# A change to a kernel

A Trainium2 kernel in Tile. Each change is traced through the code before it is run; then its result is given, and at the end why.

## The inputs

From the reference program:

~~~python
D_MODEL = 1024
BATCH = 1
SEQ = 1024
DEPTH = 1
DEC_BATCH = 1
DEC_SEQ = 1024
PAST_LEN = 128
GRID_W = 64
GLA_HEADS = 4
GLA_DK = 64
GLA_DV = 128
GLA_KEY = GLA_HEADS * GLA_DK
GLA_VAL = GLA_HEADS * GLA_DV
GLA_RANK = 16
GLA_TAU = 16.0
GLA_CHUNK = 64
POOL_GROUPS = 4
POOL_GC = 64
POOL_WIDTH = POOL_GROUPS * POOL_GC
POOL_WINDOWS = (2, 4, 8, 16)
NA_HEADS = 4
NA_HD = 64
NA_WIDTH = NA_HEADS * NA_HD
NA_WIN_R = 8
NA_WIN_C = 16
N_BRANCH = 3
D_FF = -(-8 * D_MODEL // (3 * 256)) * 256
DEEPNORM_ALPHA = (2 * DEPTH) ** 0.25
DEEPNORM_BETA = (8 * DEPTH) ** -0.25
LN_EPS = 1e-5
RMS_EPS = 1e-6
IN_SIZES = (GLA_KEY, GLA_KEY, GLA_VAL, GLA_VAL, 2 * GLA_RANK, POOL_WIDTH, 3 * NA_WIDTH, N_BRANCH * D_MODEL)
D_IN = sum(IN_SIZES)
IN_OFFSETS = [int(v) for v in np.cumsum(IN_SIZES)[:-1]]
kernel_name = 'hybrid_gla_pool_natten_encoder'
_first_inputs = setup_inputs
_narrow_inputs = setup_inputs
~~~

The reference program's inputs, by name, type and shape:

~~~text
x_prompt: float32 [1, 1024, 1024]
x_sample: float32 [1, 1024, 1024]
w_in: float32 [1, 1024, 5664]
gla_up_f: float32 [1, 16, 256]
gla_up_b: float32 [1, 16, 256]
gla_bias_f: float32 [1, 256]
gla_bias_b: float32 [1, 256]
gla_norm: float32 [1, 128]
pool_w: float32 [1, 4, 64, 64]
pool_scale: float32 [1, 256]
na_rpb: float32 [1, 4, 15, 31]
w_br_a: float32 [1, 512, 1024]
w_br_b: float32 [1, 256, 1024]
w_br_c: float32 [1, 256, 1024]
w_out: float32 [1, 1024, 1024]
ln1_g: float32 [1, 1024]
ln1_b: float32 [1, 1024]
w_gate: float32 [1, 1024, 2816]
w_up: float32 [1, 1024, 2816]
w_down: float32 [1, 2816, 1024]
ln2_g: float32 [1, 1024]
ln2_b: float32 [1, 1024]
~~~

## The kernel

This version passes the check below. Parts that the changes do not touch are left out, as marked.

~~~python
from collections import deque
import numpy as np
import concourse.bass as bass
import concourse.tile as tile
from concourse import mybir
F32 = mybir.dt.float32
F32R = mybir.dt.float32r
U32 = mybir.dt.uint32
AF = mybir.ActivationFunctionType
ALU = mybir.AluOpType
PSUM = bass.MemoryType.PSUM
DRAM = bass.MemoryType.DRAM
T = 1024
D = 1024
NK = 8
# ... lines 16 to 22 left out
MM512 = 0.227
# ... lines 24 to 30 left out
        self.hi, self.lo = hi, lo
class Side:
    def __init__(self):
        self.q = deque()
        self.after = deque()
        self.credit = 0.0
        self.rate = 0.0
    def flush(self):
        while self.after:
            self.after.popleft()[1]()
    def attach(self, steps, over_us):
# ... lines 42 to 47 stand in the diff
        while self.credit >= 1.0 and self.q:
            self.credit -= 1.0
            self.flush()
            self.q.popleft()()
    def drain(self):
        self.flush()
# ... lines 54 to 59 stand in the diff
        self.const, self.pgp, self.small, self.ps, self.dram = pools
        self.side = Side()
        self.order = []
        self.raws = []
        self.n_dma = 0
        self.n_prep = 0
        self.n_split = 0
        self.n_done = 0
        self.chunks = []
        self.pre = []
        self.outs = []
        self.nraw = NRAW
        self.kept = {}
    def page(self, name, dt=F32):
        return self.pgp.tile([128, 512], dt, tag="pg", name=name)
# ... lines 75 to 83 left out
    def split_psum(self, ps, hi, lo):
        self.nc.scalar.copy(hi, ps)
        self.nc.vector.tensor_tensor(out=lo, in0=ps, in1=hi, op=ALU.subtract)
    def unit(self, src, shape):
        _, a, b = shape
        per = max(1, 512 // b)
        raws = []
        for a0 in range(0, a, per):
            n = min(per, a - a0)
            for b0 in range(0, b, 512):
                w = min(512, b - b0)
                if isinstance(src, list):
# ... lines 96 to 101 left out
    def quartet_units(self, key, src):
# ... lines 103 to 105 left out
        if key in self.kept:
            d = self.kept[key]
            whole = {1: blocks[1, 1], 2: blocks[2, 1], 3: blocks[2, 2]}
            for j, i in enumerate(self.SUMS):
                whole[i] = d[:, j, :].rearrange("p (a b) -> p a b", a=n)
            return {i: dict(raws=[raw(whole[i])], one=True) for i in whole}
        d = self.keep(key)
# ... lines 113 to 116 left out
    def keep(self, key):
        self.kept[key] = self.dram.tile([128, 4, 512], F32, tag="t" + "_".join(map(str, key)), name="t" + "_".join(map(str, key)), bufs=1)
        return self.kept[key]
    def sum_steps(self, items):
        nc = self.nc
        steps, nop = [], lambda: None
        for j, (key, src) in enumerate(items):
            d, B = self.keep(key), {}
# ... lines 125 to 130 left out
            def sums(out, x, y, B=B, e=e):
                e.tensor_tensor(out=B[out], in0=B[x], in1=B[y], op=ALU.subtract)
            def store(B=B, d=d):
                for j, x in enumerate(((1, 1), (2, 2), (1, 2), (2, 1))):
                    nc.sync.dma_start(out=d[:, j, :], in_=B.pop(x))
            steps += [load, nop, nop, lambda f=sums: f((1, 1), (1, 2), (1, 1)), lambda f=sums: f((1, 2), (2, 2), (1, 2)),
                      lambda f=sums: f((2, 2), (2, 2), (1, 1)), lambda f=sums: f((2, 1), (2, 1), (2, 2)), nop, store]
# ... lines 138 to 140 left out
        for src, c0, n in r["src"]:
            self.nc.sync.dma_start(out=raw[:, :, c0:c0 + n], in_=src)
        r["raw"] = raw
    def split(self, src, shape=None, of=None):
        hi, lo = self.page("wh", F32R), self.page("wl", F32R)
        if shape is not None:
            n = shape * src.shape[2]
            hi, lo = (x[:, 0:n].rearrange("p (a b) -> p a b", a=shape) for x in (hi, lo))
        self.nc.scalar.copy(hi, src)
        self.side.after.append((of, lambda: self.nc.vector.tensor_tensor(out=lo, in0=src, in1=hi, op=ALU.subtract)))
        return hi, lo
    def prepare(self, u):
# ... lines 153 to 157 left out
        def comb(name, x, y):
            p = self.page("wt").rearrange("p (a b) -> p a b", a=a)
            self.nc.gpsimd.tensor_tensor(out=p, in0=x, in1=y, op=ALU.subtract)
# ... lines 161 to 195 left out
    def chunk(self, us, fn, units=(), ahead=AHEAD):
        self.chunks.append(dict(us=us, fn=fn, units=list(units), ahead=ahead))
    def hook(self, fn):
        self.chunk(0.0, fn)
    def run(self):
        order = []
        t = 0.0
        seen = set()
        for c in self.chunks:
            c["t"] = t
            for u in c["units"]:
                if id(u) not in seen:
                    seen.add(id(u))
                    u["t"] = t - u.get("lead", 0.0)
                    order.append(u)
            t += c["us"]
        order.sort(key=lambda u: u["t"])
        self.order = order
        known = {}
        for u in order:
# ... lines 216 to 222 left out
        for c in self.chunks:
            if c["us"]:
                self.side.flush()
                self.advance(c["t"] + c["us"] + c["ahead"])
                if any(u is x for u, _ in self.side.after for x in c["units"]):
                    self.side.flush()
            c["fn"]()
    def advance(self, upto):
        order = self.order
        while self.n_split < len(order) and order[self.n_split]["t"] <= upto:
            u = order[self.n_split]
# ... lines 234 to 238 left out
            while self.n_done < self.n_dma and not self.raws[self.n_done]["users"]:
                self.n_done += 1
        n = self.n_split
        while n < len(order) and order[n]["t"] <= upto + PREP:
# ... lines 243 to 245 left out
    def advance_prep(self, n):
        while self.n_prep < n:
            u = self.order[self.n_prep]
# ... lines 249 to 256 left out
    def fetch(self, n):
        while self.n_dma < n:
# ... lines 259 to 262 left out
    def const_gla(self):
# ... lines 264 to 269 left out
        for i, n in enumerate("fb"):
# ... lines 271 to 281 left out
        def fin():
            nc.scalar.copy(self.up, raw3)
            for p in (32, 96):
                sl = slice(p, p + 32)
                nc.vector.tensor_tensor(out=self.up[sl], in0=raw3[sl], in1=self.up[sl], op=ALU.subtract)
# ... lines 287 to 300 left out
    def const_misc(self):
# ... lines 302 to 305 left out
        for i, ws in enumerate(((2, 4), (8, 16))):
            for g, wd in enumerate(ws):
# ... lines 308 to 346 left out
            def f():
                b = self.bank("s")
                g = self.G[pr][hf][:, j0:j0 + 7, :]
                nc.tensor.matmul(b[:, 0:280], mt[:, 128:256], g.rearrange("p j c -> p (j c)"), start=True, stop=True)
                nc.vector.tensor_copy(g, b[:, 0:280].rearrange("p (j c) -> p j c", j=7))
                bc = lambda x: x.rearrange("p (o c) -> p o c", o=1).to_broadcast([128, 7, 40])
                nc.vector.copy_predicated(g, bc(outm[:, 40 * hf:40 * hf + 40]), bc(mt[:, 0:40]))
            return f
        return [mask] + [fin(0, hf, j0) for hf in range(2) for j0 in (0, 7)], [fin(1, hf, j0) for hf in range(2) for j0 in (0, 7)]
    def xload(self, s, half, st, hs=(0, 1)):
        for h in hs:
            for t in range(4 * half, 4 * half + 4):
                p = self.page("xs")
                self.nc.sync.dma_start(out=p, in_=self.xs[s][0, t * 128:(t + 1) * 128, h * 512:(h + 1) * 512])
                st[t, h] = p
    def xt_steps(self, S, half, st):
        def step(k):
            def f():
                b = self.bank("s")
                for i in range(4):
                    src = st[4 * half + i, k // 4][:, (k % 4) * 128:(k % 4) * 128 + 128]
                    self.nc.tensor.transpose(b[:, i * 128:(i + 1) * 128], src, self.ident)
                hi, lo = self.page("xTh", F32R), self.page("xTl", F32R)
                self.split_psum(b, hi, lo)
                S.xT[k][half] = Pair(hi, lo)
                return b
            return f
        steps = [step(k) for k in range(NK)]
        if half == 0:
            def whole(k):
                def f():
                    p = S.xT[k][0]
                    S.xf[k] = self.page("xf")
                    self.nc.gpsimd.tensor_tensor(out=S.xf[k], in0=p.hi, in1=p.lo, op=ALU.add)
                return f
            return steps, [whole(k) for k in (0, 4, 1, 5, 2, 6, 3, 7)]
        def two(k):
            def f():
# ... lines 385 to 423 stand in the diff
        return p.hi[:, c:c + 128], p.lo[:, c:c + 128]
    def w_cols(self, name, c0, n, k0=0, nk=NK):
        return self.ins[name][0, k0 * 128:(k0 + nk) * 128, c0:c0 + n].rearrange("(k p) c -> p k c", p=128)
    def fm_product(self, b, u, xT, th, last=True):
        for k in range(NK):
            p = xT[k][th]
            self.mm3(b, self.w(u, k, 0, 128), (p.hi, p.lo), k == 0, k == NK - 1)
            if k == 3 or (last and k == 7):
                self.side.tick(12 * MM512)
    def fm_unit(self, S, c0, evac):
        u = self.unit(self.w_cols("w_in", c0, 128), [128, NK, 128])
        for th in range(2):
            def f(th=th):
                b = self.bank("m")
                self.fm_product(b, u, S.xT, th, False)
                evac(b, th)
                self.side.tick(12 * MM512)
            self.chunk(24 * MM512, f, [u])
    def tm_block(self, S, c0, evac):
        us = [self.unit(self.w_cols("w_in", c0, 256, 4 * i, 4), [128, 4, 256]) for i in range(2)]
        def part(tp):
            def f():
                b = self.bank("m")
                for t in (2 * tp, 2 * tp + 1):
                    o = b[:, (t % 2) * 256:(t % 2) * 256 + 256]
                    for k in range(NK):
                        self.mm3(o, self.xt(S, k, t), self.w(us[k // 4], k % 4, 0, 256), k == 0, k == NK - 1)
                    if t % 2 == 0:
                        self.side.tick(12 * MM512)
                evac(b, tp)
                self.side.tick(12 * MM512)
            return f
        for tp in range(4):
            self.chunk(24 * MM512, part(tp), us)
    def cv_lr(self, S, first):
        nc = self.nc
        S.lrT = [None, None]
        S.cv = self.dram.tile([T, 256], F32, tag="cv", name="cv")
        banks = {}
        ks = ((0, 3), (3, 3), (6, 2))
# ... lines 464 to 471 stand in the diff
                u = self.unit([(src[:, O_CV:O_CV + 256].rearrange("(k p) c -> p k c", p=128), 0, 256),
                               (src[:, O_LR:O_LR + 32].rearrange("(k p) c -> p k c", p=128), 256, 32)], [128, n, 288])
                for j in range(2):
                    def f(i=i, j=j, k0=k0, n=n, u=u, hf=hf):
                        for t in (4 * hf + 2 * j, 4 * hf + 2 * j + 1):
                            if i == 0:
                                banks[t] = self.bank("m")
                            for kk in range(n):
                                k = k0 + kk
                                self.mm3(banks[t][:, 0:288], self.xt(S, k, t), self.w(u, kk, 0, 288), k == 0, k == NK - 1)
                            if i == 2:
                                self.cv_evac(S, banks.pop(t), t)
                        self.side.tick(2 * n * 3 * 0.123)
                    self.chunk(2 * n * 3 * 0.123, f, [u], 2.5)
    def cv_evac(self, S, b, t):
# ... lines 487 to 492 left out
        src = b[:, 256:288].rearrange("p (d r) -> p d r", d=2)
        nc.vector.tensor_copy(lr[:, :, 0:16], src)
        nc.vector.tensor_copy(lr[:, :, 32:48], src)
        nc.vector.tensor_tensor(out=lr[:, :, 16:32], in0=src, in1=lr[:, :, 0:16], op=ALU.subtract)
        if t % 2 == 0:
            S.cvs = self.page("cvs")
        nc.scalar.copy(S.cvs[:, (t % 2) * 256:(t % 2) * 256 + 256], b[:, 0:256])
# ... lines 500 to 502 left out
        if t % 4 == 3:
            lrp = S.lrp
            def step():
                b2 = self.bank("s")
                for i in range(4):
                    sl = slice(i * 128, i * 128 + 128)
                    nc.tensor.transpose(b2[:, sl], lrp[:, sl].bitcast(F32), self.ident)
                if h == 0:
                    S.lrT[0] = self.page("lrT", F32R)
                    S.lrT[1] = self.page("lrT", F32R)
                    nc.vector.memset(S.lrT[0][64:128, 0:1].bitcast(F32), 0.0)
                nc.scalar.copy(S.lrT[h][0:64, :], b2[0:64, :])
                nc.vector.tensor_copy(S.lrT[h][64:128, 1:512], b2[64:128, 0:511])
                if h == 0:
                    nc.vector.tensor_copy(S.lrT[1][64:128, 0:1], b2[64:128, 511:512])
            S.lr_steps.append(step)
    def z_steps(self, S, h):
        nc = self.nc
        st = {}
# ... lines 522 to 538 left out
        def z4(th):
            def f():
                a, t = st["a"][th], st["t"][th]
                v = self.page("zv")
                st.setdefault("v", []).append(v)
                v4 = v.rearrange("p (j l) -> p j l", j=4)
                nc.gpsimd.memset(v4[:, :, 63:64], 0.0)
                for j in range(4):
                    o = j * 128
                    nc.vector.tensor_tensor_scan(out=v[:, o + 64:o + 128], data0=a[:, o + 64:o + 128],
                                                 data1=t[:, o + 64:o + 128], initial=0.0, op0=ALU.add, op1=ALU.subtract)
                    r = slice(o + 63, o if o else 0, -1)
                    nc.vector.tensor_tensor_scan(out=self.rev(v, o, o + 63), data0=self.rev(t, o + 1, o + 64),
                                                 data1=self.rev(a, o + 1, o + 64), initial=0.0, op0=ALU.add, op1=ALU.subtract)
            return f
        def z5():
            c = self.tiny([128, 8], "zc")
            e = self.tiny([128, 8], "ze")
            for th in range(2):
                a, t, v = (x[th].rearrange("p (j l) -> p j l", j=4) for x in (st["a"], st["t"], st["v"]))
                cs = c[:, 4 * th:4 * th + 4].rearrange("p (j l) -> p j l", l=1)
                nc.vector.tensor_tensor(out=cs, in0=a[:, :, 0:1], in1=t[:, :, 0:1], op=ALU.subtract)
                nc.vector.tensor_tensor(out=cs, in0=cs, in1=v[:, :, 0:1], op=ALU.subtract)
# ... lines 562 to 575 left out
            st.clear()
        return [z1, z2, z3, z4(0), z4(1), z5]
    def rev(self, t, a, b):
        base = t[:, a:b]
        ap = [list(x) for x in base.ap]
# ... lines 581 to 602 left out
    def v_evac(self, S, pr):
        def f(b, tp):
            p = self.page("v")
            self.nc.scalar.copy(p, b)
            S.v[pr].append(p)
# ... lines 608 to 610 left out
        def f(b, tp):
            t = self.page("ogt")
            nc.scalar.activation(t, b, AF.Tanh, scale=0.5)
            nc.vector.scalar_tensor_tensor(out=t, in0=t, scalar=1.0, in1=b, op0=ALU.add, op1=ALU.mult)
            t4 = t.rearrange("p (i c) -> p i c", c=128)
            g = self.gn.rearrange("p (o c) -> p o c", o=1).to_broadcast([128, 4, 128])
            nc.gpsimd.tensor_tensor(out=t4, in0=t4, in1=g, op=ALU.mult)
            S.og[pr].append(t)
        return f
    def gla_steps(self, S, h):
        nc = self.nc
        pr, hi_ = h // 2, h % 2
        st = {}
# ... lines 624 to 626 left out
        def g1(b_):
            def f():
                b = self.bank("s")
                for j in range(4 * b_, 4 * b_ + 4):
                    nc.tensor.transpose(b[:, (j % 4) * 128:(j % 4) * 128 + 128], blk(S.k[h], j), self.ident)
                p = self.page("kt")
                nc.scalar.copy(p, b)
                st.setdefault("kt", []).append(p)
# ... lines 635 to 668 left out
            def f():
                bf = self.bank("s")
                bb = self.bank("s")
                for j in range(4 * b_, 4 * b_ + 4):
                    sl = slice((j % 4) * 128, (j % 4) * 128 + 128)
                    nc.tensor.matmul(bb[:, sl], blk(S.k[h], j)[64:128], blk(S.q[h], j)[64:128], start=True, stop=True)
                    nc.tensor.matmul(bf[:, sl], blk(S.k[h], j)[0:64], blk(S.q[h], j)[0:64], start=True, stop=True)
                a = self.page("at")
                v3 = lambda x: x.rearrange("p (j l) -> p j l", j=4)
                bc = lambda x: x.rearrange("p (o l) -> p o l", o=1).to_broadcast([128, 4, 128])
                nc.vector.tensor_tensor(out=v3(a), in0=v3(bb), in1=bc(self.w2), op=ALU.mult)
                nc.vector.copy_predicated(v3(a), bc(self.lt), v3(bf))
                st[("a", b_)] = a
            return f
        def g5(b_):
            def f():
                b = self.bank("s")
                a = st.pop(("a", b_))
                for j in range(4 * b_, 4 * b_ + 4):
                    sl = slice((j % 4) * 128, (j % 4) * 128 + 128)
                    nc.tensor.matmul(b[:, sl], a[:, sl], vv(j), start=True, stop=False)
                    nc.tensor.matmul(b[:, sl], blk(S.q[h], j), blk(st["s"], j), start=False, stop=True)
                ss = self.tiny([128, 4], "ss")
                y = self.page("y")
                for i in range(4):
                    sl = slice(i * 128, i * 128 + 128)
                    nc.scalar.activation(y[:, sl], b[:, sl], AF.Square, accum_out=ss[:, i:i + 1])
                nc.gpsimd.tensor_scalar(out=ss, in0=ss, scalar1=1.0 / 128, scalar2=RMS_EPS, op0=ALU.mult, op1=ALU.add)
                nc.gpsimd.tensor_tensor(out=ss, in0=ss, in1=self.mhalf[:, 0:4], op=ALU.pow)
                st[("o", b_)] = (b, ss, y)
            return f
        def g6(b_):
            def f():
                b, ss, y = st.pop(("o", b_))
                for i in range(4):
                    sl = slice(i * 128, i * 128 + 128)
                    nc.vector.scalar_tensor_tensor(out=y[:, sl], in0=b[:, sl], scalar=ss[:, i:i + 1], in1=og(4 * b_ + i),
                                                   op0=ALU.mult, op1=ALU.mult)
                S.ya_tok[h].append(y)
                if b_ == 1:
                    st.clear()
                    S.q[h] = S.k[h] = None
                    if hi_ == 1:
                        S.v[pr] = S.og[pr] = None
            return f
        return [g1(0), g1(1), g2(0), g2(1), g4(0), g3, g4(1), g5(0), g5(1), g6(0), g6(1)]
    def gla_y_steps(self, S):
        nc = self.nc
        S.ya = [[None, None] for _ in range(4)]
# ... lines 718 to 720 left out
                def f(h=h, th=th):
                    b = self.bank("s")
                    y = S.ya_tok[h][th]
                    for i in range(4):
                        sl = slice(i * 128, i * 128 + 128)
                        nc.tensor.transpose(b[:, sl], y[:, sl], self.ident)
                    S.ya_tok[h][th] = None
                    hi, lo = self.page("yah", F32R), self.page("yal", F32R)
                    self.split_psum(b, hi, lo)
                    S.ya[h][th] = Pair(hi, lo)
                steps.append(f)
        return steps
    def pin_evac(self, S, i):
        nc = self.nc
        def f(b, th):
            if th == 0:
                S.pseg[i] = [self.page("pseg") for _ in range(4)]
                nc.gpsimd.memset(S.pseg[i][0][:, 0:8], 0.0)
                nc.gpsimd.memset(S.pseg[i][3][:, 264:272], 0.0)
            t0 = 512 * th
            for g in range(4):
                lo, hi = max(256 * g - 8, t0), min(256 * g + 264, t0 + 512)
                if lo < hi:
                    c = lo - (256 * g - 8)
                    nc.scalar.copy(S.pseg[i][g][:, c:c + hi - lo], b[:, lo - t0:hi - t0])
        return f
    def pool_steps(self, S):
        nc = self.nc
        steps = []
        S.yb = [[None, None] for _ in range(2)]
        L = 272
        dm = {}
        for i in range(2):
            for g in range(4):
                def f(i=i, g=g):
# ... lines 756 to 773 left out
                    for s, t in src:
                        nc.vector.scalar_tensor_tensor(out=d[s, o:o + 256], in0=t[s, 8:264], scalar=self.rw[s, i:i + 1],
                                                       in1=p[s, 8:264], op0=ALU.mult, op1=ALU.subtract)
                        for edge, c, r in ((0, 8, 0), (3, 256, 8)):
                            if g == edge:
                                e = d[s, o + c - 8:o + c]
                                nc.vector.tensor_tensor(out=e, in0=t[s, c:c + 8], in1=self.rc[s, i, r:r + 8], op=ALU.mult)
                                nc.vector.tensor_tensor(out=e, in0=e, in1=p[s, c:c + 8], op=ALU.subtract)
                steps.append(f)
            for th in range(2):
                def f2(i=i, th=th):
# ... lines 785 to 789 left out
                    nc.vector.scalar_tensor_tensor(out=lo, in0=b, scalar=sc, in1=hi, op0=ALU.mult, op1=ALU.subtract)
# ... lines 791 to 794 left out
        def f(b, th):
            p = self.page("cq")
            self.nc.scalar.activation(p, b, AF.Copy, scale=-0.125)
            S.cq[pr].append(p)
        return f
    def ck_evac(self, S, pr):
        def f(b, th):
            hi, lo = self.page("ckh", F32R), self.page("ckl", F32R)
            self.split_psum(b, hi, lo)
            S.ck[pr].append(Pair(hi, lo))
# ... lines 805 to 807 left out
        S.cvh = []
# ... lines 809 to 813 left out
    def na_steps(self, S, pr):
        nc = self.nc
        st = {}
        S.yc[pr] = [None, None]
# ... lines 818 to 820 left out
        def load():
            slot, pages = 0, []
            st["v"] = {}
            for hf in range(2):
                for starts in ((0, 3, 6, 9), (12,), (2, 5, 8, 11), (4, 7, 10), (14,)):
                    n, keys = len(starts), 120 if starts[0] < 14 else 80
                    done = 0
                    while done < n:
# ... lines 829 to 840 left out
        def prep(g):
# ... lines 842 to 845 left out
            for i in range(2):
# ... lines 847 to 852 left out
                nc.gpsimd.tensor_tensor(out=lo, in0=x, in1=hi, op=ALU.subtract)
# ... lines 854 to 879 left out
        def transp(g):
            s = st.pop(("p", g))
            last = 120 if rows[g // 2] == 9 else 80
            b = self.bank("s")
            for i, n in enumerate((120, 120, last)):
                nc.tensor.transpose(b[0:n, i * 128:i * 128 + 128], s[:, i * 120:i * 120 + n], self.ident)
            p = self.page("pt")
            if last == 120:
                nc.scalar.copy(p[0:120, 0:384], b[0:120, 0:384])
            else:
                nc.scalar.copy(p[0:120, 0:256], b[0:120, 0:256])
                nc.scalar.copy(p[0:80, 256:384], b[0:80, 256:384])
            st["pt", g] = p
        def pv(g):
# ... lines 894 to 898 left out
            last = 120 if rows[rp] == 9 else 80
            for i, n in enumerate((120, 120, last)):
# ... lines 901 to 912 left out
            if g == 15:
                st.clear()
                S.cq[pr] = S.ck[pr] = None
        def step(g):
            def f():
                if g < 16:
                    score(g)
                    if g + 2 < 16:
                        prep(g + 2)
                if 0 <= g - 2 < 16:
                    transp(g - 2)
                if 0 <= g - 3 < 16:
                    pv(g - 3)
            return f
        return load, [lambda: (prep(0), prep(1))] + [step(g) for g in range(19)]
    def gates(self, S, brs):
# ... lines 929 to 936 left out
        def out(Q, c, src, b):
            p = self.page("gt") if b else src
            nc.scalar.activation(p, src, AF.Tanh, scale=0.5)
            self.side.after.append((None, lambda: nc.sync.dma_start(out=Q["d"][:, c % 10 - 1, c // 10 - 1, :], in_=p)))
# ... lines 941 to 944 left out
        def product(Q, i):
            def f():
                b, start = self.strassen_banks(Q, i)
                wh, wl = Q["ops"][i]["op"]
                for k in range(4):
                    self.mm3(b, (wh[:, k, :], wl[:, k, :]), S.gop[i][k], start and k == 0, k == 3, skip_group_check=True)
                    if k == 1:
                        self.side.tick(6 * MM512)
                Q["ops"][i].pop("op")
                if i == 1:
                    Q["s1"] = self.copy_out(b, "s1")
                elif i == 2:
                    add(Q, 11, "s1", Q.pop("Z"))
# ... lines 958 to 967 left out
                self.side.tick(6 * MM512)
            return f
        order = [(q, i) for i in (1, 2, 6, 5, 7, 4, 3) for q in (0, 1)]
        order += [x for x in self.product_order(len(qs)) if x not in order]
        for n, i in order:
            self.chunk(12 * MM512, product(qs[n], i), [qs[n]["ops"][i]], 5.0)
# ... lines 974 to 980 left out
        S.gt[br, f_, th] = t
# ... lines 982 to 1003 left out
            def f():
                g = self.bank("m")
                self.fm_product(g, ug, S.xT, th, False)
                m = self.page("gt")
                nc.scalar.activation(m, g, AF.Tanh, scale=0.5)
                self.side.tick(12 * MM512)
                gated(m, uc[f_], S.yc, th)
                S.m[f_][th] = m
                if (f_, th) == (NK - 1, 1):
                    S.yc = None
                    S.xT = [[None, None] for _ in range(NK)]
            self.chunk(30 * MM512, f, [ug, uc[f_][0]])
        def b(n, f_, th):
            def f():
                if n + 1 < len(tiles):
                    self.gate_load(S, 1, *tiles[n + 1])
                t, m = S.gt.pop((1, f_, th)), S.m[f_][th]
                gated(t, ub[f_], S.yb, th)
                nc.vector.tensor_tensor(out=m, in0=m, in1=t, op=ALU.add)
                if n == len(tiles) - 1:
                    S.yb = None
# ... lines 1025 to 1042 left out
            def f(n=n, f_=f_, th=th):
                if n + ahead < len(tiles):
                    self.gate_load(S, 0, *tiles[n + ahead])
                y = self.branch_product(ua[f_], S.ya, th)
                self.side.tick(12 * MM512)
                t, m = S.gt.pop((0, f_, th)), S.m[f_][th]
                nc.vector.scalar_tensor_tensor(out=t, in0=t, scalar=1.0, in1=y, op0=ALU.add, op1=ALU.mult)
                nc.vector.tensor_tensor(out=m, in0=m, in1=t, op=ALU.add)
                hi, lo = self.page("mh", F32R), self.page("ml", F32R)
                nc.scalar.activation(hi, m, AF.Copy, scale=0.5)
                self.side.after.append((None, lambda: nc.vector.scalar_tensor_tensor(
                    out=lo, in0=m, scalar=0.5, in1=hi, op0=ALU.mult, op1=ALU.subtract)))
                S.m[f_][th] = Pair(hi, lo)
                if n == len(tiles) - 1:
                    S.ya = None
                    self.side.flush()
            self.chunk(12 * MM512, f, [ua[f_][0]], 3.0)
    def spill(self, name, ys):
        nc, steps, back = self.nc, [], []
        for k in range(len(ys)):
            for th in range(2):
                d = self.dram.tile([128, 2, 512], F32, tag=f"{name}{k}{th}", name=f"{name}{k}{th}")
                def store(k=k, th=th, d=d):
                    y = ys[k][th]
                    for j, x in enumerate((y.hi, y.lo)):
# ... lines 1068 to 1071 left out
        def load():
            for k, th, d in back:
                y = ys[k][th] = Pair(self.page(name + "h", F32R), self.page(name + "l", F32R))
                for j, x in enumerate((y.hi, y.lo)):
                    nc.sync.dma_start(out=x.bitcast(F32), in_=d[:, j, :])
        return steps, load
    def wout(self, S, s):
        nc = self.nc
        S.acc = [[None, None] for _ in range(8)]
        S.x1f = {}
        S.xop = {i: [None] * 4 for i in range(1, 8)}
        S.x1e = self.dram.tile([T, D], F32, tag="x1e", name="x1e")
        self.hook(lambda: setattr(self, "nraw", NRAW))
        self.hook(lambda: self.ln_bcast([S], "ln1"))
        self.hook(lambda: self.side.attach(S.sums[1], 62.0))
# ... lines 1087 to 1092 left out
        for ch in range(2):
            us = []
            for i in range(4):
                src = self.ins["w_out"][0, i * 256:(i + 1) * 256, ch * 512:(ch + 1) * 512].rearrange("(k p) c -> p k c", p=128)
                us.append(self.unit(src, [128, 2, 512]))
                us[-1]["lead"] = (0.5 if ch else 0.1) * (3 - i) * 24 * MM512
            for t in range(8):
                def f(ch=ch, t=t, us=us):
# ... lines 1101 to 1105 left out
                    nc.sync.dma_start(out=a, in_=self.xs[s][0, t * 128:(t + 1) * 128, ch * 512:(ch + 1) * 512])
                    S.acc[t].append(a)
                    sl = slice(tt * 128, tt * 128 + 128)
                    for k in range(NK):
                        mp = S.m[k][th]
                        self.mm3(b, (mp.hi[:, sl], mp.lo[:, sl]), self.w(us[k // 2], k % 2, 0, 512), k == 0, k == NK - 1)
                        if k % 2 == 1:
                            self.side.tick(6 * MM512)
# ... lines 1114 to 1119 left out
                    if ch == 1 and t == 4:
                        self.side.attach([lambda k=k: self.x1_first(S, k) for k in range(NK)], 19.0)
                    if ch == 1 and t == 7:
                        self.side.drain()
                        S.late = [lambda: norm(7), lambda: spill(6), lambda: spill(7)]
                self.chunk(24 * MM512, f, us, 2.0)
    def ln_affine(self, S, t, mv, hs):
        nc = self.nc
        for h in hs:
            p = S.acc[t][h]
            nc.vector.scalar_tensor_tensor(out=p, in0=p, scalar=mv[:, 0:1], in1=S.ln[0][h], op0=ALU.subtract, op1=ALU.mult)
# ... lines 1131 to 1133 left out
    def ln_bcast(self, Ss, name):
        ln = []
        for S in Ss:
# ... lines 1137 to 1155 left out
        S.mv[t] = mv
    def x1_page(self, S, k, th):
# ... lines 1158 to 1163 left out
        nc.scalar.copy(x, b)
        S.x1f[k, th] = x
        return x
    def x1_operand(self, S, i, k, src):
        hi, lo = self.page("x1h", F32R), self.page("x1l", F32R)
        self.nc.scalar.copy(hi, src)
        self.side.after.append((None, lambda: self.nc.vector.tensor_tensor(out=lo, in0=src, in1=hi, op=ALU.subtract)))
        S.xop[i][k] = (hi, lo)
    def x1_first(self, S, k):
        self.x1_operand(S, 1 + k // 4, k % 4, self.x1_page(S, k, 0))
    def x1_second(self, S):
# ... lines 1175 to 1179 left out
        def s2(k):
            def g():
                a21, a22 = self.x1_page(S, k, 1), self.x1_page(S, k + 4, 1)
                tmp[1, k] = comb(self.nc.vector, a21, a22, ALU.add)
            return g
        def s2b(k):
            def g():
                tmp[2, k] = comb(self.nc.vector, tmp.pop((1, k)), f[k, 0], ALU.subtract)
                self.x1_operand(S, 6, k, tmp[2, k])
            return g
        def o7(k):
            def g():
                self.x1_operand(S, 7, k, comb(self.nc.vector, f.pop((k, 0)), f.pop((k, 1)), ALU.subtract))
# ... lines 1193 to 1197 left out
        def o3(k):
            def g():
                self.x1_operand(S, 3, k, comb(self.nc.vector, f.pop((k + 4, 0)), tmp.pop((2, k)), ALU.subtract))
            return g
        r = range(4)
        return [[g(k) for g in gs for k in r] for gs in ((s2, o5), (s2b,), (o7,), (o4,), (o3,))]
# ... lines 1204 to 1239 left out
    def copy_out(self, b, name):
        p = self.page(name)
        self.nc.scalar.copy(p, b)
# ... lines 1243 to 1248 left out
    def gate_up(self, S, x1_stages, at_end, end_us):
# ... lines 1250 to 1254 left out
        S.ad = [self.dram.tile([128, 4, 14, 128], F32, tag=f"a{p}", name=f"a{p}") for p in range(NP)]
        si = {}
        n0, n1 = 4, 2 * NP - 4
        def out(Q, c, src):
            if Q["gate"]:
                p = src if src is not Q.get("X") else self.page("si")
# ... lines 1261 to 1268 left out
        def product(n, Q, i):
            def f():
                b, start = self.strassen_banks(Q, i, "m" if i == 1 or n0 <= n < n1 else "s")
                wh, wl = Q["ops"][i]["op"]
                for k in range(4):
                    self.mm3(b, (wh[:, k, :], wl[:, k, :]), S.xop[i][k], start and k == 0, k == 3, skip_group_check=True)
                    if k == 1:
                        self.side.tick(6 * MM512)
                Q["ops"][i].pop("op")
                if i == 1:
                    Q["s1"] = self.copy_out(b, "s1")
                elif i == 2:
                    out(Q, 11, add(Q.pop("s1"), Q.pop("Z")))
# ... lines 1282 to 1292 left out
                if i == 3 and not Q["gate"]:
                    p = Q["p"]
                    over = 55.0 if p < 2 else 30.0 if p < NP - 2 else end_us
                    self.side.attach(self.a_steps(S, p, {c: si.pop((p, c)) for c in (11, 12, 21, 22)}), over)
                self.side.tick(6 * MM512)
# ... lines 1298 to 1300 left out
        def stage(i):
            def f():
                self.side.drain()
                if i == 0:
                    nop = lambda: None
                    self.side.attach([S.late.pop(0)] + [nop] * 6 + x1_stages[0] + [nop], 92 * MM512)
                elif i < 6:
                    self.side.attach(x1_stages[i - 1] + S.late, 46 * MM512)
                    S.late = []
            return f
        for j, (n, i) in enumerate(self.grouped_order(2 * NP)):
            if j < 28 and j % 4 == 0 and j != 4:
                self.hook(stage(j // 4))
            if n >= n1 and i != 5 and i != 3 and (n, i) == (n1 if i != 1 else n1 + 1, i):
                self.hook(lambda j=(1, 2, 6, 7, 4).index(i): at_end(j))
            if (n, i) == (n1, 5):
                self.hook(lambda: at_end(5))
            self.chunk(12 * MM512, product(n, qs[n], i), [qs[n]["ops"][i]], 5.0)
    def a_steps(self, S, p, a):
# ... lines 1320 to 1325 left out
        def sums(i):
            def f():
# ... lines 1328 to 1331 left out
                elif i == 6:
                    tmp[1] = comb(a[21], a[22], ALU.add)
                    src = tmp[2] = comb(tmp[1], a[11], ALU.subtract)
                elif i == 5:
                    src = tmp.pop(1)
                elif i == 7:
                    src = comb(a.pop(11), a.pop(21), ALU.subtract)
                elif i == 4:
                    src = a.pop(22)
                else:
                    src = comb(a.pop(12), tmp.pop(2), ALU.subtract)
# ... lines 1343 to 1345 left out
            def f():
                tmp["o", i] = self.split(tmp.pop(("s", i)))
            return f
        def store(i):
            def f():
                o = 2 * self.USE.index(i)
                for j, x in enumerate(tmp.pop(("o", i))):
                    nc.sync.dma_start(out=S.ad[p][:, :, o + j, :], in_=x.bitcast(F32).rearrange("p (t c) -> p t c", t=4))
            return f
        rounds = [[] for _ in range(10)]
        for j, i in enumerate(self.USE):
# ... lines 1357 to 1360 left out
    def down(self, Ss):
        nc = self.nc
        for S in Ss:
# ... lines 1364 to 1366 left out
        before = 24 * MM512
        for part in parts:
            ops = [self.quartet_units(("w_down", p), self.down_src(p)) for p in part]
            for j, i in enumerate(self.USE):
                for o in ops:
                    o[i]["lead"] = before * (7 - j) / 7
            before = MM512 * 60
            for s in range(len(Ss)):
                for t in range(4):
                    qs.append(dict(S=Ss[s], s=s, part=part, t=t, ops=ops, first=part is parts[0], last=part is parts[-1],
                                   end=s == len(Ss) - 1 and t == 3))
        for Q in qs:
            Q["a"] = [[None] * 4 for _ in Q["part"]]
            t, c = Q["t"], parts.index(Q["part"])
            Q["res"] = {1: [(t, 0), (t + 4, 1)], 2: [(t + 4, 0), (t, 1)]}.get(c, [])
        def load(Q, g):
            def f():
                S = Q["S"]
                for t, h in Q["res"][g:g + 1]:
                    p = S.res[t, h] = self.page("res")
                    nc.sync.dma_start(out=p, in_=S.x1e[t * 128:(t + 1) * 128, h * 512:(h + 1) * 512])
                n = 4 if g < 3 else 2
                for j, p in enumerate(Q["part"]):
                    pg = self.page("a", F32R)[:, 0:n * 128].rearrange("p (o c) -> p o c", o=n)
                    nc.sync.dma_start(out=pg.bitcast(F32), in_=S.ad[p][:, Q["t"], 4 * g:4 * g + n, :])
                    Q["a"][j][g] = pg
            return f
        def late(f=None):
            if pend:
                pend.popleft()()
            if f is not None:
                pend.append(f)
        pend = deque()
        def add(Q, t, h, b, e=None):
            S = Q["S"]
            a = S.acc[t][h]
            if a is None:
                S.acc[t][h] = b
                return
            if a is not b:
                (e or nc.vector).tensor_tensor(out=a, in0=a, in1=b, op=ALU.add)
            if (t, h) in S.res and e is None:
                nc.vector.scalar_tensor_tensor(out=a, in0=S.res.pop((t, h)), scalar=ALPHA, in1=a, op0=ALU.mult, op1=ALU.add)
        def product(Q, i):
            def f():
# ... lines 1412 to 1419 left out
                e = nc.vector if Q["last"] and Q["end"] else nc.gpsimd
                if i == 1:
                    s1 = self.copy_out(b, "s1")
                    if Q["first"]:
                        add(Q, t, 0, s1)
                    else:
                        Q["s1"] = s1
                elif i == 2:
                    add(Q, t, 0, Q.pop("Z"))
                    if "s1" in Q:
                        add(Q, t, 0, Q.pop("s1"), nc.vector)
# ... lines 1431 to 1445 left out
                elif i == 4:
# ... lines 1447 to 1451 left out
                    if Q["last"]:
                        self.finish(Q, t + 4)
                elif i == 3:
# ... lines 1455 to 1458 left out
                    if Q["last"]:
                        self.finish(Q, t)
                self.side.tick(3 * n * MM512)
            return f
        order = self.product_order(len(qs))
        loads, at, now = [], [], 0.0
        for n, i in order:
# ... lines 1466 to 1469 left out
            now += 3 * len(qs[n]["part"]) * MM512
        k, now = 0, 0.0
        while at[k] <= 9.0:
            self.pre.append(load(qs[loads[k][0]], loads[k][1]))
            k += 1
        for n, i in order:
            Q = qs[n]
            while k < len(loads) and at[k] <= now + 9.0:
                self.hook(load(qs[loads[k][0]], loads[k][1]))
                k += 1
            if Q["last"] and i == 1 and Q["t"] == 0 and Q["s"] == 0:
                self.hook(lambda: self.ln_bcast(Ss, "ln2"))
            self.chunk(3 * len(Q["part"]) * MM512, product(Q, i), [o[i] for o in Q["ops"]], 2.0)
            now += 3 * len(Q["part"]) * MM512
    def finish(self, Q, t):
        S, s = Q["S"], Q["s"]
# ... lines 1486 to 1493 left out
        if Q["end"]:
            self.side.drain()
# ... lines 1496 to 1500 left out
        else:
            a = self.held
            nop = lambda: None
            self.side.attach([a[0][0], steps[0]] + (self.outs or [nop] * 4) + [a[0][1], steps[1]], 40 * MM512)
            self.outs = a[1] + out
    def ln_affine_pre(self, S, t, halves):
        for h in halves:
            p = S.acc[t][h]
            self.nc.vector.scalar_tensor_tensor(out=p, in0=p, scalar=S.mv[t][:, 0:1], in1=S.ln[0][h],
                                                op0=ALU.subtract, op1=ALU.mult)
# ... lines 1511 to 1522 left out
    def build(self):
        Ss = [State() for _ in self.xs]
        for s, S in enumerate(Ss):
            self.sequence(Ss, s)
        self.down(Ss)
        self.run()
        self.side.drain()
    def start(self, S):
# ... lines 1531 to 1533 left out
        st = {}
# ... lines 1535 to 1540 left out
        first, whole = self.xt_steps(S, 0, st)
# ... lines 1542 to 1544 left out
        self.side.flush()
        for f in first[3:] + whole:
# ... lines 1547 to 1552 left out
        self.side.attach(self.xt_steps(S, 1, st), 11.0)
    def sequence(self, Ss, s):
        S, n, side, hook = Ss[s], len(self.xs), self.side, self.hook
        first, last = s == 0, s == n - 1
        if first:
            hook(lambda: self.start(S))
        self.cv_lr(S, first)
        nas = {}
        if first:
            items = [((n, p), self.gate_src(n, p)) for p in (0, 1, NP - 2, NP - 1) for n in ("w_gate", "w_up")]
            items += [(("w_down", p), self.down_src(p)) for p in (0, 1)]
        else:
            items = [(("w_down", p), self.down_src(p)) for p in range(2, NP)]
        S.sums = self.sum_steps(items[:5]), self.sum_steps(items[5:])
# ... lines 1567 to 1573 stand in the diff
        hook(side.drain)
        hook(lambda: setattr(self, "nraw", 4))
        hook(lambda: side.attach([f for z in zip(self.z_steps(S, 0), self.z_steps(S, 1)) for f in z], 26.0))
        self.fm_unit(S, O_CK, self.ck_evac(S, 0))
        def load_na(pr):
            load, nas[pr] = self.na_steps(S, pr)
            load()
        hook(lambda: (self.cv_halves(S), load_na(0)))
        self.fm_unit(S, O_CQ, self.cq_evac(S, 0))
        def na0():
            side.attach(nas[0] + (self.more2 if first else []), 52.0)
        hook(na0)
# ... lines 1586 to 1588 left out
        hook(lambda: load_na(1))
        self.fm_unit(S, O_CQ + 128, self.cq_evac(S, 1))
        def na1():
            side.drain()
            if first:
                self.const_misc()
            side.attach(nas[1], 52.0)
        hook(na1)
        self.fm_unit(S, O_K, self.qk_evac(S, 0, "k"))
        self.fm_unit(S, O_Q, self.qk_evac(S, 0, "q"))
        self.tm_block(S, O_OG, self.og_evac(S, 0))
        self.fm_unit(S, O_PIN + 128, self.pin_evac(S, 1))
        def gla(pr):
            a, b = self.gla_steps(S, 2 * pr), self.gla_steps(S, 2 * pr + 1)
            off, out = 5, []
            for i in range(len(a) + off):
                out += a[i:i + 1]
# ... lines 1606 to 1617 stand in the diff
        hook(g0)
        self.tm_block(S, O_V + 256, self.v_evac(S, 1))
# ... lines 1620 to 1631 stand in the diff
        self.branch_a(S)
        self.wout(S, s)
        st = {}
        def at_end(i):
            if last:
                if i == 5:
                    for f in self.pre:
                        f()
                return
            if i == 1:
                self.xload(s + 1, 0, st)
            elif i == 2:
                side.drain()
                steps, st["whole"] = self.xt_steps(Ss[s + 1], 0, st)
                side.attach(steps, 90 * MM512)
            elif i == 3:
# ... lines 1648 to 1662 stand in the diff
        self.lr_steps = []
        self.c2, self.eq, self.ek = {}, {}, {}
        self.q = [[] for _ in range(4)]
        self.k = [[] for _ in range(4)]
        self.v = [[], []]
        self.og = [[], []]
        self.ya_tok = [[] for _ in range(4)]
        self.pseg = [None, None]
        self.cq = [[], []]
        self.ck = [[], []]
        self.yc = [None, None]
        self.m = [[None, None] for _ in range(NK)]
        self.xf, self.xs, self.gd, self.gt, self.gop = {}, {}, {}, {}, None
        self.mv, self.bst = {}, {}
def encoder_kernel(tc, ins, xs, ys):
    with tc.tile_pool(name="const", bufs=1) as const, tc.tile_pool(name="pg", bufs=NPAGES) as pgp, \
            tc.tile_pool(name="small", bufs=4) as small, \
            tc.tile_pool(name="ps", bufs=4, space=PSUM) as ps, tc.tile_pool(name="dr", bufs=2, space=DRAM) as dram:
        with tc.manual_schedule():
            Kernel(tc, ins, xs, ys, (const, pgp, small, ps, dram)).build()
def shape_constants():
# ... lines 1684 to 1694 left out
    for g, w in enumerate((2, 4, 8, 16)):
# ... lines 1696 to 1719 left out
~~~

## The check

Each version is built for the chip and then run in the instruction-level simulator with its race detector on. The run must end, and the outputs must be finite and agree with the reference within bounds. A version can fail by a data race, a semaphore race, a deadlock, NaN or inf, wrong values, a read of memory that it has not written, or a refusal by the build. The simulator fills memory that was never written with NaN and refuses most reads of bytes that still belong to an earlier tile. Tile gives a tile its slot at its first write; tiles of one tag take their slots in the order in which the code first writes them, while other ready work may be reordered; a deadlock over slots is found when the kernel is built.

## Change 1, to the kernel above

~~~diff
--- before.py
+++ after.py
@@ -42,6 +42,9 @@
         self.q.extend(steps)
         self.rate = len(self.q) / max(over_us, 1e-6)
         self.credit = 0.0
+    def step(self):
+        self.flush()
+        self.q.popleft()()
     def tick(self, us):
         self.flush()
         self.credit += us * self.rate
@@ -54,6 +57,9 @@
         while self.q:
             self.q.popleft()()
             self.flush()
+def mix(*lists):
+    keyed = [((i + 0.5) / len(l), j, f) for j, l in enumerate(lists) for i, f in enumerate(l)]
+    return [f for _, _, f in sorted(keyed, key=lambda x: x[:2])]
 class Kernel:
     def __init__(self, tc, ins, xs, ys, pools):
         self.tc, self.nc, self.ins, self.xs, self.ys = tc, tc.nc, ins, xs, ys
@@ -385,39 +391,35 @@
                 a, b = steps[k](), steps[k + 4]()
                 S.xs[3, k] = self.page("xs3")
                 self.nc.vector.tensor_tensor(out=S.xs[3, k], in0=S.xf[k], in1=a, op=ALU.subtract)
-                S.xs[1, k] = self.page("xs1")
-                self.nc.scalar.copy(S.xs[1, k], a)
-                self.nc.vector.tensor_tensor(out=S.xs[1, k], in0=S.xs[1, k], in1=b, op=ALU.add)
+                S.xs[2, k] = self.page("xs2")
+                self.nc.vector.tensor_tensor(out=S.xs[2, k], in0=b, in1=S.xs[3, k], op=ALU.subtract)
             return f
         return [two(k) for k in range(4)]
     def xop_steps(self, S):
         nc, ve = self.nc, self.nc.vector
         S.gop = {i: [None] * 4 for i in range(1, 8)}
-        def operand(i, k, src):
-            hi, lo = self.page("xsh", F32R), self.page("xsl", F32R)
-            nc.scalar.copy(hi, src)
-            self.side.after.append((None, lambda: ve.tensor_tensor(out=lo, in0=src, in1=hi, op=ALU.subtract)))
-            S.gop[i][k] = (hi, lo)
-        def s2(k):
-            def f():
-                S.xs[2, k] = self.page("xs2")
-                ve.tensor_tensor(out=S.xs[2, k], in0=S.xs[1, k], in1=S.xf[k], op=ALU.subtract)
-                operand(6, k, S.xs[2, k])
-            return f
+        def operand(i, j):
+            def f(k):
+                src = S.xs.pop((j, k))
+                hi, lo = self.page("xsh", F32R), self.page("xsl", F32R)
+                nc.scalar.copy(hi, src)
+                self.side.after.append((None, lambda: ve.tensor_tensor(out=lo, in0=src, in1=hi, op=ALU.subtract)))
+                S.gop[i][k] = (hi, lo)
+            return f
+        def s1(k):
+            d = S.xs[1, k] = S.xf.pop(k)
+            ve.tensor_tensor(out=d, in0=d, in1=S.xs[2, k], op=ALU.add)
         def s4(k):
-            def f():
-                S.xf.pop(k)
-                d = S.xf.pop(k + 4)
-                ve.tensor_tensor(out=d, in0=d, in1=S.xs.pop((2, k)), op=ALU.subtract)
-                operand(3, k, d)
-            return f
-        def plain():
+            d = S.xs[4, k] = S.xf.pop(k + 4)
+            ve.tensor_tensor(out=d, in0=d, in1=S.xs[2, k], op=ALU.subtract)
+        def plain(_):
             for k in range(4):
                 for i, p in ((1, S.xT[k][0]), (2, S.xT[k + 4][0]), (4, S.xT[k + 4][1])):
                     S.gop[i][k] = (p.hi, p.lo)
-        r = range(4)
-        return ([plain] + [s2(k) for k in r] + [lambda k=k: operand(5, k, S.xs.pop((1, k))) for k in r]
-                + [lambda k=k: operand(7, k, S.xs.pop((3, k))) for k in r] + [s4(k) for k in r])
+        c6, c5, c7, c3 = operand(6, 2), operand(5, 1), operand(7, 3), operand(3, 4)
+        order = [(plain, 0)] + [(s1, 0), (s4, 0)] + [x for k in range(3) for x in ((c6, k), (s1, k + 1), (s4, k + 1))] + [(c6, 3)]
+        order += [(f, k) for f in (c5, c7, c3) for k in range(4)]
+        return [lambda f=f, k=k: f(k) for f, k in order]
     def xt(self, S, k, t):
         p = S.xT[k][t // 4]
         c = (t % 4) * 128
@@ -464,8 +466,9 @@
         for hf in range(2):
             if hf:
                 def sums():
-                    self.side.drain()
-                    self.side.attach(self.xop_steps(S), 30.0)
+                    while S.xT[NK - 1][1] is None:
+                        self.side.step()
+                    self.side.attach(self.xop_steps(S), 32.0)
                 self.hook(sums)
             for i, (k0, n) in enumerate(ks):
                 src = self.ins["w_in"][0, k0 * 128:(k0 + n) * 128, :]
@@ -1567,7 +1570,7 @@
         def gates():
             self.nraw = NRAW
             while S.gop is None or S.gop[6][3] is None:
-                side.q.popleft()()
+                side.step()
             side.attach(S.lr_steps + (self.early + self.more if first else []) + S.sums[0], 130.0)
         hook(gates)
         self.gates(S, (1, 0))
@@ -1606,12 +1609,10 @@
                 if i >= off:
                     out.append(b[i - off])
             return out
-        def mix(*lists):
-            keyed = [((i + 0.5) / len(l), j, f) for j, l in enumerate(lists) for i, f in enumerate(l)]
-            return [f for _, _, f in sorted(keyed, key=lambda x: x[:2])]
         def g0():
             side.drain()
-            a, p = gla(0), self.pool_steps(S)
+            a, p, nop = gla(0), self.pool_steps(S), lambda: None
+            p = p[0:4] + [p[6], p[4], p[7], p[5], p[8], p[9], nop, nop, p[10], nop, p[11]]
             (y, S.yc_back), (yb, S.yb_back) = self.spill("yc", S.yc), self.spill("yb", S.yb)
             z = [f for z in zip(self.z_steps(S, 2), self.z_steps(S, 3)) for f in z]
             side.attach(mix(a[0:4], y) + mix(a[4:15], z) + mix(a[15:], p + yb), 74.0)
@@ -1620,12 +1621,12 @@
         self.tm_block(S, O_OG + 256, self.og_evac(S, 1))
         def decays():
             while 3 not in S.ek:
-                side.q.popleft()()
+                side.step()
         hook(decays)
         self.fm_unit(S, O_K + 128, self.qk_evac(S, 1, "k"))
+        hook(lambda: S.yc_back())
         self.fm_unit(S, O_Q + 128, self.qk_evac(S, 1, "q"))
         hook(side.drain)
-        hook(lambda: S.yc_back())
         hook(lambda: side.attach(gla(1) + self.gla_y_steps(S), 112.0))
         self.branches_cb(S)
         hook(side.drain)
@@ -1648,15 +1649,20 @@
                 self.xload(s + 1, 1, st)
             elif i == 4:
                 side.drain()
-                side.attach(st["whole"] + self.xt_steps(Ss[s + 1], 1, st), 90 * MM512)
+                side.attach(st["whole"], 60 * MM512)
         self.gate_up(S, self.x1_second(S), at_end, 60.0 if last else 24.0)
         if last:
             hook(lambda: setattr(self, "nraw", 5))
             hook(lambda: [S.__setattr__("acc", [[None, None] for _ in range(8)]) for S in Ss])
-        def whole():
-            while not last and Ss[s + 1].xT[NK - 1][1] is None:
-                side.q.popleft()()
-        hook(whole)
+        def second_half():
+            if not last:
+                while 3 not in Ss[s + 1].xf:
+                    side.step()
+                a, b = list(side.q), self.xt_steps(Ss[s + 1], 1, st)
+                side.q.clear()
+                n = len(b) + len(a[:8])
+                side.attach(mix(a[:8], b) + a[8:], 15.0 * (len(a) + len(b)) / n)
+        hook(second_half)
 class State:
     def __init__(self):
         self.xT = [[None, None] for _ in range(NK)]
~~~

### Trace

1. The diff, hunk by hunk.
   - `Side.step`: flush, then run one queued step.
   - `mix` moves from `sequence` to module level.
   - `two(k)`: drops the `xs1` page and its ACT copy; writes `xs2` from bank `b` and `xs3`.
   - `xop_steps`: new sums `s1`, `s4` in place on `xf` pages; operands 6, 5, 7, 3 in a new step order.
   - `sums` hook: steps until `xT[7][1]` exists instead of draining; attach over 32.0.
   - `gates` and `decays`: `step()` replaces a bare `popleft`.
   - `g0`: pool steps reordered, three nops added.
   - `yc_back` moves ahead of the `O_Q + 128` unit.
   - `at_end(4)` attaches only `whole`; `second_half` mixes the second-half transposes into the next sequence's start.

2. Algebra. Let f = `xf[k]`, g = `xf[k+4]`, a and b the second-half banks. Old: xs3 = f-a, xs1 = a+b, xs2 = a+b-f, s4 = g-xs2. New: xs3 = f-a; `in0=b, in1=S.xs[3, k]` gives b-f+a; `s1` gives f+xs2 = a+b; `s4` gives g-xs2. The mapping 6←2, 5←1, 7←3, 3←4 matches the old operands. Only fp32 rounding differs.

3. Are the new operands legal? The xs2 subtraction has one PSUM input (`b`) and one SBUF input, output in SBUF. The Trainium skill's PSUM page allows a VectorE instruction at most one tensor input from PSUM, so this is allowed. `s1` and `s4` have two SBUF inputs, both whole pages starting at partition 0. In place, output equals `in0` exactly, with no shifted overlap, and `tensor_tensor` has no two-port mode.

4. Order within `xop_steps`. The list unrolls to plain; s1(0), s4(0); c6(0), s1(1), s4(1); c6(1), s1(2), s4(2); c6(2), s1(3), s4(3); c6(3); then c5, c7, c3 for k = 0..3. Does c6(k) pop xs2 before s1(k) or s4(k) reads it? For k=0 both sums come first; k=2 likewise; for k=3 c6(3) is last of its group. c5 pops (1,k) from s1, c7 pops (3,k) from `two`, c3 pops (4,k) from s4. Each key is written once and popped once. The lo subtraction is deferred in `side.after`, but its closure is defined inside `f(k)`, so `src`, `hi`, `lo` bind per call; the page stays owned until that read is issued.

5. Are operands ready for the gate products? At `gates` the loop ends on c6(3), leaving 12 steps. For a later sequence the attach adds 2 `lr_steps` and 45 sum steps: 59 steps over 130 µs, about 0.45 per µs. The order is products 1, 2, 6 for two Qs, 6×2.72 = 16.3 µs, so about 7 steps run before product 5, which needs 4. Product 7 starts after 21.8 µs, about 9 steps, needing 8. Product 3 starts after 32.7 µs, about 14 steps, needing 12. The margin at product 7 is the thinnest, yet positive. The first sequence adds `early + more`, which raises the rate. Old leftovers were nearly the same, 11 or 12.

6. `sums` without drain. `xT[7][1]` is set inside `two(3)`, whose first line runs `steps[k](), steps[k + 4]()`. FIFO order means `two(0..2)` ran too, so every `xT[k][1]` is present for hf = 1. `two(3)` finishes xs3 and xs2 within the same step. Older `a_steps` left in the queue stand ahead of the xop steps, and the `gates` loop pops them before c6(3).

7. `second_half`. `whole` fills 0, 4, 1, 5, 2, 6, 3, 7; the loop stops once 3 is present, so `two(k)` for k<4 finds its `xf`. Can `xf[7]` be missing for s4(3)? If `whole(7)` is still queued it is the head of `a[:8]`, and a sort key of at most 0.5 with list index 0 keeps it far ahead of the xop steps, which are attached later. Empty `a` is harmless: `mix` divides only inside an element, n = 4. The rate becomes n/15 per µs. `xload(s + 1, 1, st)` ran at index 3, before `whole` was attached at index 4, so `st` holds the half-1 pages.

8. Banks in cv_lr. hf = 0 keeps four "m" banks in `banks`, while `two` takes two "s" banks per step. With `bufs=4` per tag, "s" has room, and both banks are finished with by the xs2 subtraction of that step. `a_steps`, as far as printed, takes no bank.

9. Page demand here. Old: xs3, xs1, xs2 and eight xf make 20 pages; new: 16. Half-1 `xs` input pages live longer, but eight of those replace the 16 `xT` pages and 8 sums that the old hook forced out before cv_lr. No growth is found here.

10. Pool order. Per i there are four f and two f2, so p[4], p[5] belong to i=0 and p[6..9] to i=1. The new list is 0-3, 6, 4, 7, 5, 8, 9, nop, nop, 10, nop, 11: each f2 still follows its own four f. Would p[6] overwrite what p[4] reads through `dm`? The key of `dm` stands in left-out lines, so this stays open. `yb` stores follow all of p inside one list, and `mix` keeps order within a list.

11. `yc_back` earlier. Could it read DRAM before the stores are issued? The y stores sit in `mix(a[0:4], y)`; the z steps for heads 2 and 3 sit in the next group. `decays` steps until `3 not in S.ek` fails, so FIFO has run every store. The sync DMA through a DRAM tile is then ordered by Tile's tracked read-after-write. Eight pages are taken one unit sooner, overlapping the last pool steps. Remaining steps also free pages (`S.q[h] = S.k[h] = None`, v and og). NPAGES and part of the live set are left out, so the total cannot be formed.

12. `step()` flushes pending lo subtractions earlier than a bare pop did, in their original order. The module-level `mix` is visible to `sequence` and to `second_half`. The tuple assignment with a trailing lambda parses as three values.

13. Weighing. No printed line yields a certain fault. The riskiest access is the `xs2` page, now produced from PSUM in `two` and read by three consumers; the unrolled order in step 4 closes it, with s1 and s4 before c6 for every k. Open remainders are a slot deadlock from the eight early `yc` pages and the `dm` key; neither is supported by printed code. The forecast is a pass.

Verdict before the run: it passes the check (chance of passing: 74 in 100).

### Result

The version passed the check.

## Why change 1 passed

A near version read memory that it had not written, or went out of bounds:

~~~text
RuntimeError: Attempt to read data for sbuf tensor wl_12345 (id: 2084) accessed memory that's potentially conflicting with
  - wh_12182 (line 77, 
~~~

From that version to this one:

~~~diff
--- before.py
+++ after.py
@@ -43,4 +43,7 @@
         self.rate = len(self.q) / max(over_us, 1e-6)
         self.credit = 0.0
+    def step(self):
+        self.flush()
+        self.q.popleft()()
     def tick(self, us):
         self.flush()
@@ -465,5 +468,5 @@
                 def sums():
                     while S.xT[NK - 1][1] is None:
-                        self.side.q.popleft()()
+                        self.side.step()
                     self.side.attach(self.xop_steps(S), 32.0)
                 self.hook(sums)
@@ -1568,5 +1571,5 @@
             self.nraw = NRAW
             while S.gop is None or S.gop[6][3] is None:
-                side.q.popleft()()
+                side.step()
             side.attach(S.lr_steps + (self.early + self.more if first else []) + S.sums[0], 130.0)
         hook(gates)
@@ -1619,5 +1622,5 @@
         def decays():
             while 3 not in S.ek:
-                side.q.popleft()()
+                side.step()
         hook(decays)
         self.fm_unit(S, O_K + 128, self.qk_evac(S, 1, "k"))
@@ -1655,5 +1658,5 @@
             if not last:
                 while 3 not in Ss[s + 1].xf:
-                    side.q.popleft()()
+                    side.step()
                 a, b = list(side.q), self.xt_steps(Ss[s + 1], 1, st)
                 side.q.clear()
~~~

The weak place is the deferred subtraction in `split`: `hi` is copied at once, but `lo`'s only write waits in `side.after`. In `a_steps`, one step does `tmp["o", i] = self.split(...)` and a later one, `store(i)`, sends both pages out with `nc.sync.dma_start`. Unless a flush falls between them, the store's read of `wl` is written into the program before the subtraction that fills it.

The old `sums` hook was safe through `self.side.drain()`, which flushes after every pop; `tick` flushes too. The new version puts up to eight queued steps, likely `a_steps` of the last parts, among the transposes by `mix(a[:8], b)`, and leaves `a[8:]` behind them. The `sums` and `gates` loops then pop these in a row, with no chunk start between pops.

`step()` runs `self.flush()` before `self.q.popleft()()`, so a split's `lo` is written before the next step runs. The near version differs only by bare pops. Its message has a read of `wl_12345` meeting bytes of `wh_12182`; both are names `split` gives to pages of tag "pg". The reader and the loop are not named; the `store` DMA under `sums` or `gates` is likely. Tile's rule that a slot comes at the first write, with the message and a diff that only adds the flush, decides that a `wl` page was read before its deferred write.

On a chip. No chip run of this version is shown, and a pass in the simulator leaves that open.

The trace in hindsight. The outcome was right, but the deciding line was only brushed. Step 12 notes that `step()` "flushes pending lo subtractions earlier than a bare pop did" and treats this as harmless; it is what keeps `store(i)` from reading an unwritten `wl`. Step 6 had the other half, that `a_steps` are popped in the `gates` loop, and did not join the two.

Step 13 is false in "The riskiest access is the xs2 page": the near version's message names a deferred `lo` page, `wl`, instead, which `store` likely reads. The other counts recompute: 59 steps, 16.3 µs, 20 against 16 pages.

The pass settles step 10's doubt about `dm` and step 11's about a slot deadlock, for the simulator. Both rested on left-out lines, as did step 8's bank claim for `a_steps`.

To carry over. When a drain of a step queue is replaced by a loop of pops, or other steps are mixed into that queue, check for each step that reads a page whether the write was deferred to a side list, and that a flush stands between the two steps.
